# A change to a kernel

A Trainium2 kernel in Tile. Each change is traced through the code before it is run; then its result is given, and at the end why.

## The inputs

From the reference program:

~~~python
D_MODEL = 1024
BATCH = 1
SEQ = 256
DEPTH = 1
MEM_LEN = 256
CHUNK = 64
ML_HEADS = 4
ML_DV = D_MODEL // ML_HEADS
ML_DQK = ML_DV // 2
ML_QK_W = ML_HEADS * ML_DQK
ML_V_W = ML_HEADS * ML_DV
GDN_DK = 128
GDN_DV = 128
GDN_QK_HEADS = D_MODEL // GDN_DK
GDN_V_HEADS = 2 * GDN_QK_HEADS
GDN_QK_W = GDN_QK_HEADS * GDN_DK
GDN_V_W = GDN_V_HEADS * GDN_DV
GDN_CONV_CH = 2 * GDN_QK_W + GDN_V_W
CONV_K = 4
XA_HEADS = 4
XA_DH = D_MODEL // XA_HEADS
N_EXPERTS = 32
TOP_K = 4
D_EXPERT = D_MODEL
SWIGLU_LIMIT = 7.0
SWIGLU_ALPHA = 1.702
MOE_BLOCK = 256
DN_ALPHA = (2 * DEPTH) ** 0.25
DN_BETA = (8 * DEPTH) ** -0.25
LN_EPS = 1e-5
RMS_EPS = 1e-6
IN_SPLITS = (ML_QK_W, ML_QK_W, ML_V_W, ML_V_W, 2 * ML_HEADS,
             GDN_CONV_CH, GDN_V_W, GDN_V_HEADS, GDN_V_HEADS, D_MODEL, D_MODEL)
IN_W = sum(IN_SPLITS)
kernel_name = 'hybrid_mlstm_gdn_xattn_moe_deepnorm'
~~~

The reference program's inputs, by name, type and shape:

~~~text
x: float32 [1, 256, 1024]
mem: float32 [1, 256, 1024]
ln_in_g: float32 [1024]
ln_in_b: float32 [1024]
w_in: float32 [1, 1024, 11304]
ml_gate_bias: float32 [1, 8]
ml_norm_g: float32 [1, 1024]
gdn_conv_w: float32 [1, 4, 4096]
gdn_a_log: float32 [1, 16]
gdn_dt_bias: float32 [1, 16]
gdn_norm_g: float32 [1, 128]
w_branch_ml: float32 [1, 1024, 1024]
w_branch_gdn: float32 [1, 2048, 1024]
w_mix_out: float32 [1, 1024, 1024]
ln1_g: float32 [1, 1024]
ln1_b: float32 [1, 1024]
xa_wq: float32 [1, 1024, 1024]
xa_wk: float32 [1, 1024, 1024]
xa_wv: float32 [1, 1024, 1024]
xa_wo: float32 [1, 1024, 1024]
ln2_g: float32 [1, 1024]
ln2_b: float32 [1, 1024]
w_router: float32 [1, 1024, 32]
b_router: float32 [1, 32]
w_gu: float32 [1, 32, 1024, 2048]
b_gu: float32 [1, 32, 2048]
w_dn: float32 [1, 32, 1024, 1024]
b_dn: float32 [1, 32, 1024]
ln3_g: float32 [1, 1024]
ln3_b: float32 [1, 1024]
~~~

## The kernel

This version passes the check below. Parts that the changes do not touch are left out, as marked.

~~~python
from contextlib import ExitStack
import concourse.bass as bass
import concourse.tile as tile
from concourse import mybir
from concourse._compat import with_exitstack
F32 = mybir.dt.float32
F32R = mybir.dt.float32r
BF16 = mybir.dt.bfloat16
I32 = mybir.dt.int32
U32 = mybir.dt.uint32
AF = mybir.ActivationFunctionType
OP = mybir.AluOpType
AX = mybir.AxisListType
PSUM = bass.MemoryType.PSUM
DRAM = bass.MemoryType.DRAM
S = 256
D = 1024
KT = 8
CH = 64
NCH = S // CH
HQ = 8
HV = 16
MH = 4
NE = 32
CAP = 64
ALPHA = 2.0 ** 0.25
NEG = -1.0e30
RING1, RING2, RING3 = 6, 8, 6
RING = RING1 + RING2 + RING3
GM_AT = []
IY = 6
LN1Y = 1
GM_PRE = 3
MQ0, MK0, MV0, MO0, MIF0 = 0, 512, 1024, 2048, 3072
CV0, GZ0, GA0, GM0, GG0 = 3080, 7176, 9224, 9256, 10280
class Block:
    def __init__(self, w2d, r0, c0, x, tm=False, first=True, last=True, evac=None, before=None, after=None):
        self.w2d, self.r0, self.c0, self.x, self.tm = w2d, r0, c0, x, tm
        self.first, self.last, self.evac, self.before, self.after = first, last, evac, before, after
        self.ps, self.half_evac = None, None
@with_exitstack
def tile_layer(ctx: ExitStack, tc: tile.TileContext, A, out, stop=None):
# ... lines 43 to 47 left out
    const = ctx.enter_context(tc.tile_pool(name="const", bufs=1))
    keep = ctx.enter_context(tc.tile_pool(name="keep", bufs=1))
    dram = ctx.enter_context(tc.tile_pool(name="dram", bufs=1, space=DRAM))
    pctx = ctx.enter_context(ExitStack())
    psum = pctx.enter_context(tc.tile_pool(name="psum", bufs=1, space=PSUM))
    sm = ctx.enter_context(tc.tile_pool(name="small", bufs=2))
    rctx = ctx.enter_context(ExitStack())
    wpool = rctx.enter_context(tc.tile_pool(name="wpool", bufs=1, side="right"))
    actx = ctx.enter_context(ExitStack())
    act1 = actx.enter_context(tc.tile_pool(name="act1", bufs=6, side="right"))
    tmp = actx.enter_context(tc.tile_pool(name="tmp", bufs=9, side="right"))
    lctx = ctx.enter_context(ExitStack())
    act2 = lctx.enter_context(tc.tile_pool(name="act2", bufs=9))
    mk_pool = lctx.enter_context(tc.tile_pool(name="mix_small", bufs=1))
    def ps_proj(name):
        return psum.tile([128, 512], F32, name=name, tag="pp", bufs=3)
    def ps_misc(name):
        return psum.tile([128, 512], F32, name=name, tag="pt", bufs=5)
    def a1(shape, dt, name):
        return act1.tile(shape, dt, name=name, tag="a1")
    def a2(shape, dt, name):
        return act2.tile(shape, dt, name=name, tag="a2")
    def t2(shape, name, dt=F32):
        return tmp.tile(shape, dt, name=name, tag="t2")
    def bcast_row(dst, ap1d):
        nc.gpsimd.dma_start(dst, bass.AP(tensor=ap1d.tensor, offset=ap1d.offset, ap=[[0, 128], [1, D]]))
    def dump(t):
        nc.sync.dma_start(out[0].rearrange("(t p) d -> p t d", p=128), t)
    blocks = []
    sides = []
    def load(b):
        b.raw = wpool.tile([128, KT, 256], F32, name="w_raw", tag="w_raw", bufs=2)
        for kh in range(2):
            r0 = b.r0 + kh * 512
            nc.sync.dma_start(b.raw[:, 4 * kh:4 * kh + 4],
                              b.w2d[r0:r0 + 512, b.c0:b.c0 + 256].rearrange("(k p) c -> p k c", p=128))
        b.hi, b.lo = [], []
    def split_part(b, c):
        if b.tm:
            shape, raw = [128, 4, 256], b.raw[:, 4 * c:4 * c + 4]
        else:
            shape, raw = [128, KT, 128], b.raw[:, :, c * 128:(c + 1) * 128]
        sp = wpool.tile([128, 2] + shape[1:], F32R, name="w_sp", tag="w_sp", bufs=4)
        hi, lo = sp[:, 0], sp[:, 1]
        nc.scalar.copy(hi, raw)
        nc.vector.tensor_sub(lo, raw, hi)
        b.hi.append(hi)
        b.lo.append(lo)
    def half(b, c):
        xh, xl = b.x
        if b.ps is None:
            if b.last:
                b.ps = ps_proj("ps_proj").rearrange("p (c t) -> p c t", c=2)
            else:
                b.ps = [ps_proj("ps_proj0")[:, :256], ps_proj("ps_proj1")[:, :256]]
        cs = slice(c * 128, (c + 1) * 128)
        o = b.ps[c] if isinstance(b.ps, list) else b.ps[:, c]
        for k in range(KT):
            st, sp = b.first and k == 0, b.last and k == KT - 1
            if b.tm:
                wh, wl = b.hi[k // 4][:, k % 4], b.lo[k // 4][:, k % 4]
                nc.tensor.matmul(o, xh[:, k, cs], wh, start=st, stop=False, skip_group_check=True)
                nc.tensor.matmul(o, xh[:, k, cs], wl, start=False, stop=False, skip_group_check=True)
                nc.tensor.matmul(o, xl[:, k, cs], wh, start=False, stop=sp, skip_group_check=True)
            else:
                wh, wl = b.hi[c][:, k], b.lo[c][:, k]
                nc.tensor.matmul(o, wh, xh[:, k], start=st, stop=False, skip_group_check=True)
                nc.tensor.matmul(o, wh, xl[:, k], start=False, stop=False, skip_group_check=True)
                nc.tensor.matmul(o, wl, xh[:, k], start=False, stop=sp, skip_group_check=True)
    def step_sides():
        for g in list(sides):
            try:
                next(g)
            except StopIteration:
                sides.remove(g)
    def drain(g):
        if g in sides:
            for _ in g:
                pass
            sides.remove(g)
    def spawn(g):
        sides.append(g)
        try:
            next(g)
        except StopIteration:
            sides.remove(g)
        return g
    def run_blocks(seq, ahead=()):
        full = list(seq) + list(ahead)
        def get(i):
            return full[i] if i < len(full) else None
        prev = None
        for i, b in enumerate(seq):
            for c in range(2):
                if c == 0:
                    for j in (i, i + 1, i + 2):
                        nb = get(j)
                        if nb is not None and not hasattr(nb, "raw"):
                            load(nb)
                    while len(b.hi) < 2:
                        split_part(b, len(b.hi))
                nb = get(i + 1)
                if nb is not None and len(nb.hi) == c:
                    split_part(nb, c)
                if c == 0 and b.before:
                    b.before()
                if not b.first and c == 0:
                    b.ps = full[i - 1].ps if i else prev_ps
                half(b, c)
                if b.half_evac:
                    spawn(b.half_evac(b.ps[:, c], c))
                step_sides()
                if c == 0 and prev is not None and prev.last and prev.evac:
                    spawn(prev.evac(prev.ps))
                    prev = None
            prev = b
        if prev is not None and prev.evac:
            spawn(prev.evac(prev.ps))
    def evac_now(gen):
        for _ in gen:
            pass
    ident = const.tile([128, 128], F32, name="ident")
    imj = const.tile([128, 128], F32, name="imj")
    nc.gpsimd.iota(imj, pattern=[[1, 128]], base=0, channel_multiplier=-1, allow_small_or_imprecise_dtypes=True)
    nc.vector.tensor_scalar(ident, imj, 0.0, None, op0=OP.is_equal)
    ones = const.tile([128, 128], F32, name="ones")
    nc.vector.memset(ones, 1.0)
    eps_ln = const.tile([128, 1], F32, name="eps_ln")
    nc.vector.memset(eps_ln, 1e-5)
    eps_rms = const.tile([128, 1], F32, name="eps_rms")
    nc.vector.memset(eps_rms, 1e-6)
    mt = a1([128, 2, D], F32, "mem_t")
    for t in range(2):
        nc.sync.dma_start(mt[:, t], mem2[t * 128:(t + 1) * 128])
    hres = keep.tile([128, 2, D], F32, name="hres")
    gb_in = a2([128, 2, D], F32, "ln_in_gb")
    bcast_row(gb_in[:, 0], A["ln_in_g"])
    bcast_row(gb_in[:, 1], A["ln_in_b"])
    def ln_norm(gb, mv, split_t=False):
        sd = sm.tile([128, 2], F32, name="ln_sd")
        nc.scalar.activation(sd, mv[:, :, 1], AF.Sqrt, bias=eps_ln)
        rs = sm.tile([128, 2], F32, name="ln_rs")
        nc.vector.reciprocal(rs, sd)
        for t in range(2):
            nc.vector.scalar_tensor_tensor(hres[:, t], hres[:, t], mv[:, t, 0:1], gb[:, 0], op0=OP.subtract, op1=OP.mult)
            nc.vector.scalar_tensor_tensor(hres[:, t], hres[:, t], rs[:, t:t + 1], gb[:, 1], op0=OP.mult, op1=OP.add)
            yield
    def transpose_split(src, hi, lo):
        for kp in range(KT // 2):
            ps = ps_misc("ps_tr").rearrange("p (k t) -> p k t", k=2)
            for k in range(2):
                for t in range(2):
                    nc.tensor.transpose(ps[:, k, t * 128:(t + 1) * 128],
                                        src[:, t, (2 * kp + k) * 128:(2 * kp + k + 1) * 128], ident)
            nc.scalar.copy(hi[:, 2 * kp:2 * kp + 2], ps)
            nc.vector.tensor_sub(lo[:, 2 * kp:2 * kp + 2], ps, hi[:, 2 * kp:2 * kp + 2])
            yield
    def small_params():
        P = {}
        P["smif"] = mk_pool.tile([128, KT, 8], F32, name="smif")
        P["sgab"] = mk_pool.tile([128, KT, 32], F32, name="sgab")
        nc.gpsimd.dma_start(P["smif"], w_in[:, MIF0:MIF0 + 8].rearrange("(k p) c -> p k c", p=128))
        nc.gpsimd.dma_start(P["sgab"], w_in[:, GA0:GA0 + 32].rearrange("(k p) c -> p k c", p=128))
        rb = P["rb"] = mk_pool.tile([128, 2], F32, name="rb")
        nc.gpsimd.memset(rb, 0.0)
        def col(dst, ap, off, n, step):
            nc.gpsimd.dma_start(dst, bass.AP(tensor=ap.tensor, offset=ap.offset + off, ap=[[step, n], [1, 1]]))
# ... lines 215 to 225 left out
    P = small_params()
# ... lines 227 to 230 left out
    mask128 = mk_pool.tile([128, 128], F32, name="mask128")
    nc.vector.tensor_scalar(mask128, imj, 0.0, NEG, op0=OP.is_lt, op1=OP.mult)
    mask_t = mk_pool.tile([128, CH], F32, name="mask_t")
    mask_n = mk_pool.tile([128, CH], F32, name="mask_n")
    for par in range(2):
        q = slice(par * 64, par * 64 + 64)
        nc.vector.tensor_scalar(mask_t[q], imj[q, par * 64:par * 64 + 64], 0.0, NEG, op0=OP.is_lt, op1=OP.mult)
        nc.vector.tensor_scalar(mask_n[q], imj[q, par * 64:par * 64 + 64], 0.0, NEG, op0=OP.is_ge, op1=OP.mult)
    sel_m = mk_pool.tile([MH, MH, 128], F32, name="sel_m")
    nc.vector.tensor_copy(sel_m, ident[:MH, :MH][:, :, None].to_broadcast([MH, MH, 128]))
    sel_p = a2([16, HQ, 2, 64], F32, "sel_p")
    r16 = mk_pool.tile([16, 2, HQ], F32, name="r16")
    nc.vector.tensor_copy(r16, ident[:16, :16].rearrange("r (p h) -> r p h", p=2))
    nc.vector.tensor_copy(sel_p, r16.rearrange("r p h -> r h p")[:, :, :, None].to_broadcast([16, HQ, 2, 64]))
    rst = mk_pool.tile([96, 2, 3, HQ], F32, name="rst")
# ... lines 246 to 248 left out
    sgn = mk_pool.tile([128, 1], F32, name="sgn")
# ... lines 250 to 254 left out
    for par in range(2):
        nc.gpsimd.tensor_copy(wsm[:, :, 96 + 8 * par:104 + 8 * par], gab[:, :, 0, par])
        nc.gpsimd.tensor_copy(wsm[:, :, 32 + 8 * par:40 + 8 * par], gab[:, :, 1, par])
    hT_hi = a1([128, KT, S], F32R, "hT_hi")
    hT_lo = a1([128, KT, S], F32R, "hT_lo")
    memT_hi = a1([128, KT, S], F32R, "memT_hi")
    memT_lo = a1([128, KT, S], F32R, "memT_lo")
    kT_sp = a1([128, KT, S], F32, "kT_sp")
    kT_d = dram.tile([128, KT * S], F32, name="kT_d")
    C = {}
    def gen_ln_in():
        st = sm.tile([128, 2, 2, 6], F32, name="ln_st0")
        mv = sm.tile([128, 2, 2], F32, name="ln_mv0")
        for t in range(2):
            for i in range(2):
                nc.vector.bn_stats(st[:, t, i], hres[:, t, i * 512:(i + 1) * 512])
            nc.vector.bn_aggr(mv[:, t], st[:, t])
        yield
        yield from ln_norm(gb_in, mv)
        yield from transpose_split(hres, hT_hi, hT_lo)
    def ev_xk(u):
        def f(ps):
            nc.scalar.copy(kT_sp[:, 2 * u:2 * u + 2], ps)
            if u == 3:
                nc.gpsimd.dma_start(kT_d, kT_sp.rearrange("p k t -> p (k t)"))
            return
            yield
        return f
    def gen_rows():
        fac = mk_pool.tile([128, 1], F32, name="fac")
# ... lines 285 to 292 left out
        cw = C["cw"] = mk_pool.tile([128, 4, 32], F32, name="cw")
        nc.vector.tensor_copy(cw, pv[:, 0:128].rearrange("p (j t) -> p j t", j=4))
        ng = C["ng"] = mk_pool.tile([128, 9], F32, name="ng")
        nc.vector.tensor_copy(ng, pv[:, 128:137])
        yield
        ps = ps_misc("ps_small")
# ... lines 299 to 302 left out
        stack = C["stack"] = mk_pool.tile([96, S], F32, name="stack")
        nc.vector.memset(stack, 0.0)
        L = slice(64, 112)
        R = a2([128, 8, S], F32, "row_tmp")
# ... lines 307 to 318 left out
        nc.scalar.activation(sp_l[L], sp_w[L], AF.Ln)
        nc.vector.scalar_tensor_tensor(sp_u[L], sp_w[L], 1.0, sp_u[L], op0=OP.subtract, op1=OP.subtract)
        nc.vector.reciprocal(sp_w[L], sp_w[L])
        yield
        nc.vector.tensor_mul(sp_u[L], sp_u[L], sp_w[L])
# ... lines 324 to 338 left out
        mc = C["mc"] = mk_pool.tile([MH, S], F32, name="mc")
# ... lines 340 to 347 left out
        gcol = C["gcol"] = mk_pool.tile([128, NCH, 3, HQ], F32, name="gcol")
        nc.vector.tensor_copy(gcol, pg)
        edec = C["edec"] = mk_pool.tile([128, NCH, HQ], F32, name="edec")
        nc.vector.tensor_sub(edec, gcol[:, :, 2], gcol[:, :, 0])
        nc.scalar.activation(edec, edec, AF.Exp)
        egam = C["egam"] = mk_pool.tile([128, NCH, HQ], F32, name="egam")
# ... lines 354 to 364 left out
        egt = C["egt"] = mk_pool.tile([128, NCH, HV], F32, name="egt")
        nc.scalar.activation(egt, pe1, AF.Exp)
        mflo = C["mflo"] = mk_pool.tile([128, 2, MH], F32, name="mflo")
        nc.scalar.activation(mflo, pc[:, :, 1], AF.Exp, scale=-1.0)
        mcol = C["mcol"] = mk_pool.tile([128, 2, MH], F32, name="mcol")
        nc.vector.tensor_copy(mcol, pc[:, :, 0])
    def gen_decay():
# ... lines 372 to 376 left out
        for hp in range(4):
            pd = ps_misc("ps_dec").rearrange("p (h c i) -> p h c i", h=2, c=NCH)
            for k in range(2):
                nc.tensor.matmul(pd[:, k], sel_p[:, 2 * hp + k].rearrange("r a j -> r (a j)"), gam,
                                 start=True, stop=True)
            hs = slice(2 * hp, 2 * hp + 2)
            gc = gcol[:, :, 0, hs].rearrange("p c h -> p h c")
            nc.vector.tensor_tensor(e_t[:, hs], pd, gc[:, :, :, None].to_broadcast([128, 2, NCH, CH]), op=OP.subtract)
            ms = slice(8 * hp, 8 * hp + 8)
            nc.vector.scalar_tensor_tensor(en2[:, ms], et2[:, ms], -1.0, mask_n[:, None, :].to_broadcast([128, 8, CH]),
                                           op0=OP.mult, op1=OP.add)
            nc.vector.tensor_tensor(et2[:, ms], et2[:, ms], mask_t[:, None, :].to_broadcast([128, 8, CH]), op=OP.add)
            yield
        for hp in range(2):
            ms = slice(16 * hp, 16 * hp + 16)
            nc.scalar.activation(en2[:, ms], en2[:, ms], AF.Exp)
            nc.scalar.activation(et2[:, ms], et2[:, ms], AF.Exp)
    kq, vP, kdt = [], [], []
    ssk = mk_pool.tile([128, HQ, NCH], F32, name="ssk")
    ssq = mk_pool.tile([128, HQ, NCH], F32, name="ssq")
    b2 = mk_pool.tile([128, NCH, HQ], F32, name="b2")
    begam = mk_pool.tile([128, NCH, HQ], F32, name="begam")
    rbeta = mk_pool.tile([128, NCH, HQ], F32, name="rbeta")
    def conv_taps(ps, ch0):
        cw = C["cw"]
        y = t2([128, 2, S], "cv_y")
        for c in range(2):
            nc.scalar.activation(y[:, c], ps[:, c], AF.Copy, scale=cw[:, 3, ch0 + c:ch0 + c + 1])
        for j in range(1, 4):
            for c in range(2):
                nc.vector.scalar_tensor_tensor(y[:, c, j:], ps[:, c, :S - j], cw[:, 3 - j, ch0 + c:ch0 + c + 1],
                                               y[:, c, j:], op0=OP.mult, op1=OP.add)
        return y
    def ev_k(u, is_q):
        def f(ps):
            if not kq:
                for i in range(2):
                    kq.append(a2([128, 4, NCH, 2, CH], F32, f"kq{i}"))
                    kdt.append(a2([128, 4, NCH, 128], F32, f"kdt{i}"))
            y = conv_taps(ps, 2 * u + (0 if is_q else 8))
            yield
            kd = a1([128, 2, 8, 128], F32, "kdup")
            dup = kd[:, 0].rearrange("p (h c) (a i) -> p h c a i", h=2, a=2)
            nc.scalar.activation(dup.rearrange("p h c a i -> p (h c) a i"),
                                 y.rearrange("p h (c i) -> p (h c) i", i=CH)[:, :, None, :].to_broadcast([128, 8, 2, CH]),
                                 AF.Silu)
            g, h0 = u // 2, 2 * (u % 2)
            nc.gpsimd.tensor_copy(kq[g][:, h0:h0 + 2, :, int(is_q)].rearrange("p h c i -> p (h c) i"),
                                  dup[:, :, :, 0].rearrange("p h c i -> p (h c) i"))
            sq = kd[:, 1]
            nc.scalar.activation(sq, dup.rearrange("p h c a i -> p (h c) (a i)"), AF.Square)
            yield
            yield
            p = ps_misc("ps_sq")
            for m in range(8):
                nc.tensor.matmul(p[:, m:m + 1], sq[:, m], ones[:, 0:1], start=True, stop=True)
            nc.vector.tensor_copy((ssq if is_q else ssk)[:, 2 * u:2 * u + 2], p[:, 0:8].rearrange("p (h c) -> p h c", h=2))
            if is_q:
                return
            for hh in range(2):
                pk = ps_misc("ps_kt").rearrange("p (c d) -> p c d", c=NCH)
                for c in range(NCH):
                    nc.tensor.transpose(pk[:, c], dup[:, hh, c].rearrange("p a i -> p (a i)"), ident)
                for c in range(NCH):
                    nc.scalar.activation(kdt[g][:, h0 + hh, c], pk[:, c], AF.Copy,
                                         scale=C["edec"][:, c, 2 * u + hh:2 * u + hh + 1])
                yield
        return f
    def gen_kk():
        e_t, e_n, gcol = C["e_t"], C["e_n"], C["gcol"]
        t = sm.tile([128, NCH, HQ], F32, name="b2_t")
# ... lines 448 to 465 left out
    def gen_inv():
        a_n = C["e_n"]
        an2 = a_n.rearrange("p h c j -> p (h c) j")
        a_d = dram.tile([4, 32, 32, 32], F32, name="a_d")
# ... lines 470 to 479 left out
        for _ in range(4):
# ... lines 481 to 492 left out
        xt_d = dram.tile([4, 32, 32, 32], F32, name="xt_d")
        x_d = dram.tile([2, 32, 32, 32], F32, name="x_d")
# ... lines 495 to 504 left out
        for _ in range(IY):
# ... lines 506 to 525 left out
    def ev_v(u):
        def f(ps):
            if not vP:
                for i in range(2):
                    vP.append(a2([128, 4, NCH, 128], F32, f"vP{i}"))
            y = conv_taps(ps, 16 + 2 * u)
            yield
            vt = t2([128, NCH, 2, CH], "v_t")
            nc.scalar.activation(vt.rearrange("p c a i -> p a c i"), y.rearrange("p a (c i) -> p a c i", i=CH), AF.Silu)
            yield
            yield
            pv = ps_misc("ps_vt").rearrange("p (c d) -> p c d", c=NCH)
            for c in range(NCH):
                nc.tensor.transpose(pv[:, c], vt[:, c].rearrange("p a i -> p (a i)"), ident)
            for c in range(NCH):
                nc.scalar.activation(vP[u // 4][:, u % 4, c], pv[:, c], AF.Copy, scale=rbeta[:, c, u:u + 1])
            C["v_done"] = C.get("v_done", 0) + 1
        return f
    oss = mk_pool.tile([128, NCH, HQ], F32, name="oss")
    def gen_scan():
        x_t = C["x_t"].rearrange("p (h c) i -> p h c i", h=HQ)
        attn = C["e_t"]
        egam, egt = C["egam"], C["egt"]
        st = a2([128, HQ, 2, 128], F32, "state")
        for c in range(NCH):
            V = {}
            def key_state(g):
                gs = slice(4 * g, 4 * g + 4)
                p = ps_misc("ps_ks").rearrange("p (h d) -> p h d", h=4)
                for k in range(4):
                    for par in range(2):
                        nc.tensor.matmul(p[par * 64:par * 64 + 64, k], kq[g][:, k, c, 0], st[:, 4 * g + k, par],
                                         start=True, stop=True)
                t1 = t2([128, 4, 128], "sc_t")
                nc.vector.tensor_mul(t1, p, begam[:, c, gs][:, :, None].to_broadcast([128, 4, 128]))
                nc.vector.tensor_sub(vP[g][:, :, c], vP[g][:, :, c], t1)
            def solve(g):
                gs = slice(4 * g, 4 * g + 4)
                p = ps_misc("ps_vn").rearrange("p (h d) -> p h d", h=4)
                for k in range(4):
                    for par in range(2):
                        q = slice(par * 64, par * 64 + 64)
                        nc.tensor.matmul(p[q, k], x_t[q, 4 * g + k, c], vP[g][q, k, c], start=True, stop=True)
                V[g] = t2([128, 4, 128], "vn")
                nc.scalar.copy(V[g], p)
                if c:
                    p = ps_misc("ps_qs").rearrange("p (h d) -> p h d", h=4)
                    for k in range(4):
                        for par in range(2):
                            nc.tensor.matmul(p[par * 64:par * 64 + 64, k], kq[g][:, k, c, 1], st[:, 4 * g + k, par],
                                             start=True, stop=True)
                    nc.vector.tensor_mul(vP[g][:, :, c], p, egam[:, c, gs][:, :, None].to_broadcast([128, 4, 128]))
            def update(g):
                gs = slice(4 * g, 4 * g + 4)
                if c + 1 < NCH:
                    if c:
                        nc.vector.tensor_mul(st[:, gs], st[:, gs],
                                             egt[:, c, 8 * g:8 * g + 8].rearrange("p (h a) -> p h a", a=2)[:, :, :, None]
                                             .to_broadcast([128, 4, 2, 128]))
                    for par in range(2):
                        q = slice(par * 64, par * 64 + 64)
                        p = ps_misc("ps_ds").rearrange("p (h d) -> p h d", h=4)
                        for k in range(4):
                            nc.tensor.matmul(p[:, k], kdt[g][q, k, c], V[g][q, k], start=True, stop=True)
                        if c:
                            nc.vector.tensor_add(st[:, gs, par], st[:, gs, par], p)
                        else:
                            nc.vector.tensor_copy(st[:, gs, par], p)
            def output(g):
                gs = slice(4 * g, 4 * g + 4)
                o = vP[g][:, :, c]
                p = ps_misc("ps_o").rearrange("p (h d) -> p h d", h=4)
                for k in range(4):
                    for par in range(2):
                        q = slice(par * 64, par * 64 + 64)
                        nc.tensor.matmul(p[q, k], attn[q, 4 * g + k, c], V[g][q, k], start=True, stop=True)
                if c:
                    nc.vector.tensor_add(o, o, p)
                else:
                    nc.vector.tensor_copy(o, p)
                osq = t2([128, 4, 128], "o_sq")
# ... lines 607 to 621 left out
        t = sm.tile([128, NCH, HQ], F32, name="os_t")
        nc.vector.tensor_scalar(t, ssq.rearrange("p h c -> p c h"), 128e-6, 128e-12, op0=OP.mult, op1=OP.add)
        nc.vector.scalar_tensor_tensor(t, oss, 1.0 / 128.0, t, op0=OP.mult, op1=OP.add)
        nc.scalar.activation(t, t, AF.Sqrt)
        nc.vector.reciprocal(t, t)
        oT = C["oT"] = [a2([128, KT, S], F32, f"oT{g}") for g in range(2)]
        for g in range(2):
# ... lines 629 to 637 left out
    M = {}
    def ev_mqk(u):
        def f(ps):
            if "qk" not in M:
                M["qk"] = a1([128, 2, MH, S], F32, "mqk")
            nc.scalar.activation(M["qk"][:, u // 2, 2 * (u % 2):2 * (u % 2) + 2], ps, AF.Copy,
                                 scale=1.0 if u < 2 else 128.0 ** -0.5)
            return
            yield
        return f
    def ev_mv(u):
        def f(ps):
            if "v" not in M:
                M["v"] = a1([128, 2, MH, 256], F32, "mvt")
            nc.scalar.copy(M["v"][:, :, u], ps)
            return
            yield
        return f
    def gen_mlstm():
        mqk, mvt, mc, mcol, mflo = M["qk"], M["v"], C["mc"], C["mcol"], C["mflo"]
        hm = M["h"] = a1([128, 2, D], F32, "hm")
        v4 = mk_pool.tile([128, 3, MH, 2], F32, name="ml_v")
        E = {}
# ... lines 661 to 674 left out
        def values(hd):
# ... lines 676 to 678 left out
            for t in range(2):
                pj = [e[:, 0:128]] if t == 0 else [e[:, 128:256], e[:, 256:384]]
                for jt, p in enumerate(pj):
                    nc.tensor.matmul(pn[:, t], p, mvt[:, jt, hd], start=jt == 0, stop=jt == t)
# ... lines 683 to 686 left out
            nc.vector.tensor_max(d, d, mflo[:, :, hd])
            nc.vector.reciprocal(d, d)
            for t in range(2):
                nc.scalar.activation(hm[:, t, hd * 256:(hd + 1) * 256], pn[:, t], AF.Copy, scale=v4[:, 0, hd, t:t + 1])
# ... lines 691 to 700 left out
        yield
        nc.scalar.activation(v4[:, 2], v4[:, 1], AF.Sqrt, bias=eps_rms, scale=1.0 / 256.0)
        nc.vector.reciprocal(v4[:, 2], v4[:, 2])
        for hd in range(MH):
            for t in range(2):
                hh = hm[:, t, hd * 256:(hd + 1) * 256]
                nc.vector.tensor_scalar(hh, hh, v4[:, 2, hd, t:t + 1], None, op0=OP.mult)
    def ev_gm(u):
        def f(ps):
            if "gm" not in M:
                M["gm"] = a1([128, KT, S], F32, "gm")
            nc.scalar.activation(M["gm"][:, 2 * u:2 * u + 2], ps, AF.Sigmoid)
            return
            yield
        return f
    def ev_mo(u):
        def f(ps):
            drain(M["gen"])
            if "hT" not in M:
                M["hT"] = (a1([128, KT, S], F32R, "hmT_hi"), a1([128, KT, S], F32R, "hmT_lo"))
            hi, lo = M["hT"]
            hm, ng = M["h"], C["ng"]
            sg = t2([128, 2, S], "gate_s")
            nc.scalar.activation(sg, ps, AF.Sigmoid)
            yield
            p = ps_misc("ps_hmT").rearrange("p (k t) -> p k t", k=2)
            for k in range(2):
                for t in range(2):
                    nc.tensor.transpose(p[:, k, t * 128:(t + 1) * 128],
                                        hm[:, t, (2 * u + k) * 128:(2 * u + k + 1) * 128], ident)
            for k in range(2):
                nc.vector.scalar_tensor_tensor(sg[:, k], p[:, k], ng[:, 2 * u + k:2 * u + k + 1], sg[:, k],
                                               op0=OP.mult, op1=OP.mult)
            ks = slice(2 * u, 2 * u + 2)
            nc.scalar.copy(hi[:, ks], sg)
            nc.vector.tensor_sub(lo[:, ks], sg, hi[:, ks])
        return f
    def ev_yml(u):
        def f(ps):
            m = M["gm"][:, 2 * u:2 * u + 2]
            nc.vector.tensor_mul(m, m, ps)
            return
            yield
        return f
    og = []
    def ev_gz(u):
        def f(ps):
            drain(C["scan"])
            if len(og) <= u // 4:
                og.append((a2([128, KT, S], F32R, f"og_hi{u // 4}"), a2([128, KT, S], F32R, f"og_lo{u // 4}")))
            sg = t2([128, 2, S], "gate_s")
            nc.scalar.activation(sg, ps, AF.Silu)
            hi, lo = og[u // 4]
            ks = slice(2 * (u % 4), 2 * (u % 4) + 2)
            nc.vector.tensor_mul(sg, sg, C["oT"][u // 4][:, ks])
            yield
            nc.scalar.copy(hi[:, ks], sg)
            nc.vector.tensor_sub(lo[:, ks], sg, hi[:, ks])
# ... lines 759 to 761 left out
    def ev_gg(u):
        def f(ps):
            gg_s[u] = t2([128, 2, S], "gg_s")
            nc.scalar.activation(gg_s[u], ps, AF.Sigmoid)
            return
            yield
        return f
    def ev_yg(u):
        def f(ps):
            if not mT:
                mT.extend([a1([128, KT, S], F32R, "mT_hi"), a1([128, KT, S], F32R, "mT_lo")])
            sg = gg_s[u]
            ks = slice(2 * u, 2 * u + 2)
            for c in range(2):
                nc.vector.tensor_mul(sg[:, c], sg[:, c], ps[c])
            nc.vector.tensor_add(sg, sg, M["gm"][:, ks])
            nc.scalar.copy(mT[0][:, ks], sg)
            nc.vector.tensor_sub(mT[1][:, ks], sg, mT[0][:, ks])
            return
            yield
        return f
    LN = {}
    def ev_res(which, u, normed=None):
        def f(ps, t):
            if which not in LN:
                LN[which] = (sm.tile([128, 2, 4, 6], F32, name=f"ln_st{which}"), sm.tile([128, 2, 4], F32, name=f"ln_mv{which}"))
            st, mv = LN[which]
            cs = slice(u * 256, (u + 1) * 256)
            nc.vector.scalar_tensor_tensor(hres[:, t, cs], hres[:, t, cs], ALPHA, ps, op0=OP.mult, op1=OP.add)
            nc.vector.bn_stats(st[:, t, u], hres[:, t, cs])
            if u == 3:
                nc.vector.bn_aggr(mv[:, t, 0:2], st[:, t])
                nc.scalar.activation(mv[:, t, 2:3], mv[:, t, 1:2], AF.Sqrt, bias=eps_ln)
                nc.vector.reciprocal(mv[:, t, 3:4], mv[:, t, 2:3])
                nc.vector.tensor_scalar(hres[:, t], hres[:, t], mv[:, t, 0:1], mv[:, t, 3:4], op0=OP.subtract, op1=OP.mult)
                if normed:
                    normed(t)
            return
            yield
        return f
    xh = (hT_hi, hT_lo)
    wbm, wbg = A["w_branch_ml"][0], A["w_branch_gdn"][0]
    seq = [Block(A["xa_wk"][0], 0, u * 256, (memT_hi, memT_lo), evac=ev_xk(u)) for u in range(4)]
    conv = []
    for u, is_q in ((0, 1), (1, 1), (0, 0), (2, 1), (1, 0), (3, 1), (2, 0), (3, 0)):
        conv.append(Block(w_in, 0, CV0 + (0 if is_q else 1024) + u * 256, xh, evac=ev_k(u, bool(is_q))))
    side_m = ([Block(w_in, 0, MQ0 + u * 256, xh, evac=ev_mqk(u)) for u in range(4)] +
              [Block(w_in, 0, MV0 + u * 256, xh, tm=True, evac=ev_mv(u)) for u in range(4)])
    for u in range(8):
        conv.append(Block(w_in, 0, CV0 + 2048 + u * 256, xh, evac=ev_v(u)))
        conv.append(side_m[u])
        if u in GM_AT:
            conv.append(Block(w_in, 0, GM0 + GM_AT.index(u) * 256, xh, evac=ev_gm(GM_AT.index(u))))
    gm_b = [Block(w_in, 0, GM0 + u * 256, xh, evac=ev_gm(u)) for u in range(len(GM_AT), 4)]
    ph2 = gm_b[:GM_PRE] + [Block(w_in, 0, MO0 + u * 256, xh, evac=ev_mo(u)) for u in range(4)] + gm_b[GM_PRE:]
    yml = [Block(wbm, 0, u * 256, None, evac=ev_yml(u)) for u in range(4)]
    gz = [Block(w_in, 0, GZ0 + u * 256, xh, evac=ev_gz(u)) for u in range(8)]
    br = []
    for u in range(4):
        br.append(Block(w_in, 0, GG0 + u * 256, xh, evac=ev_gg(u)))
        br.append(Block(wbg, 0, u * 256, None, last=False))
        br.append(Block(wbg, 1024, u * 256, None, first=False, evac=ev_yg(u)))
    mix = [Block(A["w_mix_out"][0], 0, u * 256, None, tm=True) for u in range(4)]
    for u in range(4):
        mix[u].half_evac = ev_res(1, u)
    load(seq[0])
    for t in range(2):
        nc.sync.dma_start(hres[:, t], x2[t * 128:(t + 1) * 128])
    for _ in transpose_split(mt, memT_hi, memT_lo):
        pass
    for c in range(2):
        split_part(seq[0], c)
    g_ln = spawn(gen_ln_in())
    run_blocks(seq, conv[:2])
    drain(g_ln)
    g_rows = spawn(gen_rows())
    conv[0].before = None
    def start_kk():
        def g():
            yield from gen_kk()
            yield from gen_inv()
            while C.get("v_done", 0) < HQ:
                yield
            yield from gen_scan()
        C["scan"] = spawn(g())
    conv[10].before = start_kk
    def start_decay():
        spawn(gen_decay())
    conv[5].before = start_decay
    run_blocks(conv, ph2[:2])
    for g in list(sides):
        if g is not C["scan"]:
            drain(g)
    M["gen"] = spawn(gen_mlstm())
    run_blocks(ph2, yml[:2])
    for g in list(sides):
        if g is not C["scan"]:
            drain(g)
    for b in yml:
# ... lines 861 to 864 left out
        drain(g)
    for u in range(4):
        br[3 * u + 1].x = og[0]
        br[3 * u + 2].x = og[1]
    run_blocks(br, mix[:2])
    for g in list(sides):
        drain(g)
    for b in mix:
        b.x = mT
    XA = {}
    def gen_mem2():
        mt2 = a1([128, 2, D], F32, "mem_t2")
        nc.gpsimd.dma_start(mt2, mem2.rearrange("(t p) d -> p t d", p=128))
        XA["m_hi"] = a1([128, KT, S], F32R, "memT2_hi")
        XA["m_lo"] = a1([128, KT, S], F32R, "memT2_lo")
        gb1 = XA["gb1"] = a1([128, 2, D], F32, "ln1_gb")
        bcast_row(gb1[:, 0], A["ln1_g"])
        bcast_row(gb1[:, 1], A["ln1_b"])
        for _ in range(3):
            yield
        yield from transpose_split(mt2, XA["m_hi"], XA["m_lo"])
    g_mem = spawn(gen_mem2())
    xv_b = [Block(A["xa_wv"][0], 0, u * 256, None, tm=True) for u in range(4)]
    xq_b = [Block(A["xa_wq"][0], 0, u * 256, None) for u in range(4)]
    wo_b = [Block(A["xa_wo"][0], 0, u * 256, None, tm=True) for u in range(4)]
    for u in range(4):
        wo_b[u].half_evac = ev_res(2, u)
    run_blocks(mix, xv_b[:2])
    drain(g_mem)
    for g in list(sides):
        drain(g)
    for b in xv_b:
        b.x = (XA["m_hi"], XA["m_lo"])
    lctx.close()
    late = ctx.enter_context(tc.tile_pool(name="late", bufs=1, reuse_waits="tile"))
    ring1 = ctx.enter_context(tc.tile_pool(name="ring1", bufs=RING1, reuse_waits="tile"))
    xctx = ctx.enter_context(ExitStack())
    xa2 = xctx.enter_context(tc.tile_pool(name="xa2", bufs=3, reuse_waits="tile"))
    def ax(shape, dt, name):
        return xa2.tile(shape, dt, name=name, tag="ax")
    W = {"n": 0, "pool2": None, "t": {}}
    def load_expert_tile():
# ... lines 907 to 912 left out
        if r < RING1:
            w = ring1.tile([128, 2 * D], F32, name="ew1", tag="ew1")
        elif r < RING1 + RING2:
            w = W["pool2"].tile([128, 2 * D], F32, name="ew2", tag="ew2")
        elif r < RING1 + RING2 + 2:
            w = wpool.tile([128, 2 * D], F32, name="ew3", tag="w_raw", bufs=2)
        else:
            w = wpool.tile([128, 2 * D], F32, name="ew4", tag="w_sp", bufs=4)
        if i < 8:
            nc.sync.dma_start(w, A["w_gu"][0, e, i * 128:(i + 1) * 128, :])
        else:
            k = i - 8
            nc.sync.dma_start(w.rearrange("p (k c) -> p k c", k=2),
                              A["w_dn"][0, e, k * 256:(k + 1) * 256, :].rearrange("(k p) c -> p k c", p=128))
        W["t"][e, i] = w
    gbr = late.tile([32, 128], F32, name="gbr")
    for i, nm in enumerate(("ln1_g", "ln1_b", "ln2_g", "ln2_b")):
        nc.gpsimd.dma_start(gbr[8 * i:8 * i + 8], A[nm].rearrange("o (k p) -> (o k) p", p=128))
    gbc = late.tile([128, 32], F32, name="gbc")
    wr = late.tile([128, KT, NE], F32, name="wr")
    nc.gpsimd.dma_start(wr, A["w_router"][0].rearrange("(k p) e -> p k e", p=128))
    br = late.tile([128, 1], F32, name="br")
    nc.gpsimd.memset(br, 0.0)
    nc.gpsimd.dma_start(br[0:NE], A["b_router"].rearrange("o e -> e o"))
    bgu = late.tile([128, 512], F32, name="bgu")
    for g in range(4):
        nc.gpsimd.dma_start(bgu[g * 32:(g + 1) * 32], A["b_gu"][0, :, g * 512:(g + 1) * 512])
    bdn = late.tile([64, 512], F32, name="bdn")
    for g in range(2):
        nc.gpsimd.dma_start(bdn[g * 32:(g + 1) * 32], A["b_dn"][0, :, g * 512:(g + 1) * 512])
    io32 = late.tile([128, NE], F32, name="io32")
    nc.gpsimd.iota(io32, pattern=[[1, NE]], base=0, channel_multiplier=0, allow_small_or_imprecise_dtypes=True)
    io64 = late.tile([128, CAP], F32, name="io64")
    nc.gpsimd.iota(io64, pattern=[[1, CAP]], base=0, channel_multiplier=0, allow_small_or_imprecise_dtypes=True)
    tri = late.tile([128, 128], BF16, name="tri")
    nc.vector.tensor_scalar(tri, imj, 0.0, None, op0=OP.is_gt)
    ones_b = late.tile([128, 128], BF16, name="ones_b")
    nc.vector.memset(ones_b, 1.0)
    def affine_col(dst, src, k, on_act, c0=16):
        g, b = gbc[:, c0 + k:c0 + k + 1], gbc[:, c0 + 8 + k:c0 + 9 + k]
        if on_act:
            nc.scalar.activation(dst, src, AF.Identity, bias=b, scale=g)
        else:
            nc.vector.tensor_scalar(dst, src, g, b, op0=OP.mult, op1=OP.add)
    def gen_ln1():
        pg2 = ps_misc("ps_g2")
        nc.tensor.transpose(pg2[:, :32], gbr, ident[:32, :32])
        nc.vector.tensor_copy(gbc, pg2[:, :32])
        hi = XA["h_hi"] = a1([128, KT, S], F32R, "h1T_hi")
        lo = XA["h_lo"] = a1([128, KT, S], F32R, "h1T_lo")
        for _ in range(LN1Y):
            yield
        for kp in range(KT // 2):
            ps = ps_misc("ps_tr").rearrange("p (k t) -> p k t", k=2)
            for t in range(2):
                for k in range(2):
                    nc.tensor.transpose(ps[:, k, t * 128:(t + 1) * 128],
                                        hres[:, t, (2 * kp + k) * 128:(2 * kp + k + 1) * 128], ident)
            h = t2([128, 2, S], "h1T")
            for k in range(2):
                affine_col(h[:, k], ps[:, k], 2 * kp + k, bool(k), 0)
            nc.scalar.copy(hi[:, 2 * kp:2 * kp + 2], h)
            nc.vector.tensor_sub(lo[:, 2 * kp:2 * kp + 2], h, hi[:, 2 * kp:2 * kp + 2])
            yield
        kT = XA["kT"] = a1([128, KT, S], F32, "kT")
        nc.gpsimd.dma_start(kT.rearrange("p k t -> p (k t)"), kT_d)
        gb1 = XA["gb1"]
        for t in range(2):
            yield
            nc.vector.tensor_mul(hres[:, t], hres[:, t], gb1[:, 0])
            yield
            nc.vector.tensor_add(hres[:, t], hres[:, t], gb1[:, 1])
    def ev_xv(u):
        def f(ps):
            if "v" not in XA:
                XA["v"] = a1([128, 2, D], F32, "xv")
            nc.scalar.copy(XA["v"][:, :, u * 256:(u + 1) * 256], ps)
            return
            yield
        return f
    def attention(hd, q):
        kT = XA["kT"]
        if "o" not in XA:
            XA["o"] = (ax([128, KT, S], F32R, "xoT_hi"), ax([128, KT, S], F32R, "xoT_lo"))
        pss = ps_misc("ps_xs").rearrange("p (t m) -> p t m", t=2)
        pb = t2([128, 2, S], "x_p")
        v4 = sm.tile([128, 2, 4], F32, name="x_v")
# ... lines 1000 to 1004 left out
        for t in range(2):
            nc.scalar.activation(pb[:, t], pss[:, t], AF.Exp, bias=v4[:, t, 0:1], accum_out=v4[:, t, 1:2])
        nc.vector.reciprocal(v4[:, :, 2], v4[:, :, 1])
        for t in range(2):
            nc.vector.tensor_scalar(pb[:, t], pb[:, t], v4[:, t, 2:3], None, op0=OP.mult)
# ... lines 1010 to 1018 left out
        for d in range(2):
            for m in range(2):
                c0 = hd * 256 + d * 128
                nc.tensor.matmul(po[:, d], XA["v"][:, m, c0:c0 + 128], pT[:, m], start=m == 0, stop=m == 1)
        ks = slice(2 * hd, 2 * hd + 2)
        nc.scalar.copy(XA["o"][0][:, ks], po)
        nc.vector.tensor_sub(XA["o"][1][:, ks], po, XA["o"][0][:, ks])
    def ev_xq(u):
        def f(ps):
            q = t2([128, 2, S], "x_q")
            nc.scalar.activation(q, ps, AF.Copy, scale=1.0 / 16.0)
            yield
            yield from attention(u, q)
        return f
    for u in range(4):
        xv_b[u].evac = ev_xv(u)
        xq_b[u].evac = ev_xq(u)
    def fetch():
        if W["n"] < RING1:
            load_expert_tile()
    def fetch2():
        while W["n"] < RING1 + RING2:
            load_expert_tile()
    for b in xv_b + xq_b:
        b.before = fetch
    wo_b[1].before = fetch2
    g_ln1 = spawn(gen_ln1())
    run_blocks(xv_b[:3], xq_b[:2])
    while "kT" not in XA:
        next(g_ln1)
    for b in xq_b:
        b.x = (XA["h_hi"], XA["h_lo"])
    run_blocks(xq_b, xv_b[3:] + wo_b[:1])
    run_blocks(xv_b[3:], wo_b[:2])
    for g in list(sides):
        drain(g)
    for b in wo_b:
        b.x = XA["o"]
    while W["n"] < RING1:
        load_expert_tile()
    if stop == "h1":
        dump(hres)
        return
    actx.close()
    W["pool2"] = ring2 = ctx.enter_context(tc.tile_pool(name="ring2", bufs=RING2, side="right", reuse_waits="tile"))
    run_blocks(wo_b)
    while W["n"] < RING:
        load_expert_tile()
    z = hres
    h2T = ax([128, KT, S], F32, "h2T")
    for kp in range(KT // 2):
        ps = ps_misc("ps_h2T").rearrange("p (k t) -> p k t", k=2)
# ... lines 1071 to 1080 left out
    lgT = sm.tile([128, S], F32, name="lgT", bufs=1)
# ... lines 1082 to 1087 left out
    moe = ctx.enter_context(tc.tile_pool(name="moe", bufs=1, reuse_waits="tile"))
    mt2 = ctx.enter_context(tc.tile_pool(name="moe_tmp", bufs=6, reuse_waits="tile"))
    psum = ctx.enter_context(tc.tile_pool(name="psum2", bufs=1, space=PSUM, reuse_waits="tile"))
    def m2(shape, name, dt=F32):
        return mt2.tile(shape, dt, name=name, tag="t2")
    def ps_x(name):
        return psum.tile([128, 512], F32, name=name, tag="px", bufs=2)
    def ps_gu(name):
        return psum.tile([128, 512], F32, name=name, tag="pgu", bufs=2)
    pacc = [[psum.tile([128, 512], F32, name=f"pacc{t}{n}") for n in range(2)] for t in range(2)]
    lg = moe.tile([128, 2, NE], F32, name="lg")
    nc.vector.tensor_reduce(lg, pl2.rearrange("p t g e -> p t e g"), axis=AX.X, op=OP.add)
    top = moe.tile([128, 2, 8], F32, name="top")
    tix = moe.tile([128, 2, 8], U32, name="tix")
# ... lines 1102 to 1104 left out
    tif = moe.tile([128, 2, 8], F32, name="tif")
    nc.vector.tensor_copy(tif, tix)
    oh4 = moe.tile([128, 2, 4, NE], F32, name="oh4")
# ... lines 1108 to 1110 left out
    rtd = moe.tile([128, 2, NE], F32, name="rtd")
    nc.vector.tensor_reduce(rtd, oh4.rearrange("p t k e -> p t e k"), axis=AX.X, op=OP.add)
    rtb = moe.tile([128, 2, NE], BF16, name="rtb")
# ... lines 1114 to 1120 left out
    pos = moe.tile([128, 2, NE], F32, name="pos")
    nc.vector.scalar_tensor_tensor(pos, pp[:, 0:2], 1.0, rtd, op0=OP.add, op1=OP.mult)
    nc.vector.tensor_scalar(pos, pos, -1.0, None, op0=OP.add)
    EB = 2
    XG = {}
    def gather(b):
        oh = mt2.tile([128, 2, EB, CAP], F32, name="oh", tag="oh", bufs=2)
# ... lines 1128 to 1131 left out
        xg = mt2.tile([128, KT, EB, CAP], F32, name="xg", tag="xg", bufs=2)
# ... lines 1133 to 1142 left out
    cnt = moe.tile([128, NE], F32, name="cnt")
    nc.vector.tensor_copy(cnt, pp[:, 2])
    gather(0)
    w4 = moe.tile([128, 2, 4], F32, name="w4")
    wsum = moe.tile([128, 2, 2], F32, name="wsum")
    nc.vector.tensor_tensor(w4, top[:, :, 0:4], top[:, :, 0:1].to_broadcast([128, 2, 4]), op=OP.subtract)
    nc.scalar.activation(w4, w4, AF.Exp)
    nc.vector.tensor_reduce(wsum[:, :, 0], w4, axis=AX.X, op=OP.add)
    nc.vector.reciprocal(wsum[:, :, 1], wsum[:, :, 0])
    nc.vector.tensor_mul(w4, w4, wsum[:, :, 1:2].to_broadcast([128, 2, 4]))
    for t in range(2):
        nc.vector.tensor_mul(oh4[:, t], oh4[:, t], w4[:, t][:, :, None].to_broadcast([128, 4, NE]))
    gate = moe.tile([128, 2, NE], F32, name="gate")
    nc.vector.tensor_reduce(gate, oh4.rearrange("p t k e -> p t e k"), axis=AX.X, op=OP.add)
    ov = moe.tile([128, NE], F32, name="ov")
    nc.vector.tensor_scalar(ov, cnt, float(CAP), None, op0=OP.is_gt)
    zr32 = moe.tile([128, NE], F32, name="zr32")
    nc.vector.memset(zr32, 0.0)
    rank = moe.tile([128, NE], F32, name="rank")
    nc.vector.tensor_tensor_scan(rank, zr32, ov, 0.0, op0=OP.add, op1=OP.add)
    nov = moe.tile([1, 1], I32, name="nov")
    nc.vector.tensor_copy(nov, rank[0:1, NE - 1:NE])
    gov = moe.tile([128, 2, NE], F32, name="gov")
    nc.vector.scalar_tensor_tensor(gov, pos, float(CAP), gate, op0=OP.is_ge, op1=OP.mult)
    def expert_biases():
# ... lines 1168 to 1174 left out
        for t in range(2):
            for n in range(2):
                q = slice(n * 32, n * 32 + 32)
                nc.tensor.matmul(pacc[t][n], gT[q, t * 128:(t + 1) * 128], bdn[q], start=True, stop=False,
                                 skip_group_check=True)
    def swiglu(pg, pu):
        g = m2([128, 512], "sw_g")
        nc.vector.tensor_scalar(g, pg, 7.0, None, op0=OP.min)
        sg = m2([128, 512], "sw_s")
        nc.scalar.activation(sg, g, AF.Sigmoid, scale=1.702)
        u = m2([128, 512], "sw_u")
        nc.vector.tensor_scalar(u, pu, 7.0, -7.0, op0=OP.min, op1=OP.max)
        nc.vector.scalar_tensor_tensor(g, u, 1.0, g, op0=OP.add, op1=OP.mult)
        nc.vector.tensor_mul(g, g, sg)
        return g
    def combine(e, ct, y):
        for t in range(2):
            for n in range(2):
                q = slice(n * 64, n * 64 + 64)
                nc.tensor.matmul(pacc[t][n], ct[q, t * 128:(t + 1) * 128], y[q], start=False, stop=e == NE - 1,
                                 skip_group_check=True)
    def overflow(acc, ovt, brow, ovw):
        hT, aT = ovt[:, 0], ovt[:, 1]
        cur = moe.tile([128, 1], F32, name="cur")
        nc.vector.memset(cur, 1.0)
        sel = moe.tile([128, NE], F32, name="ov_sel")
        gc = moe.tile([128, 4], F32, name="ov_gc")
        scr = moe.tile([128, NE], F32, name="ov_scr")
        eid = moe.tile([1, 1], I32, name="ov_eid")
# ... lines 1204 to 1252 left out
    def expert(e):
# ... lines 1254 to 1257 left out
        og = mt2.tile([128, 2, 2, CAP], F32, name="ohg", tag="t1", bufs=3)
# ... lines 1259 to 1290 left out
        ct = mt2.tile([128, S], F32, name="ct", tag="t1", bufs=3)
        nc.vector.tensor_copy(ct, pc[:, :S])
        py = ps_x("ps_y")
# ... lines 1294 to 1301 left out
    for e in range(NE):
        while W["n"] < min(NE * 12, 12 * (e + 1) + RING):
            load_expert_tile()
        if e == NE - 1:
            acc = ring1.tile([128, 2, D], F32, name="acc", tag="ew1")
            gb2 = ring1.tile([128, 2, D], F32, name="ln2_gb", tag="ew1")
            bcast_row(gb2[:, 0], A["ln2_g"])
            bcast_row(gb2[:, 1], A["ln2_b"])
            gb3 = ring2.tile([128, 2, D], F32, name="ln3_gb", tag="ew2")
# ... lines 1311 to 1315 left out
            ovt = ring2.tile([128, 2, KT, 128], F32, name="ov_t", tag="ew2")
            brow = ring2.tile([128, 2 * D], F32, name="ov_b", tag="ew2")[0:1]
            ovw = [ring2.tile([128, 2 * D], F32, name="ov_w", tag="ew2") for _ in range(2)]
# ... lines 1319 to 1325 left out
    st3 = moe.tile([128, 2, 2, 6], F32, name="ln_st3")
    mv3 = moe.tile([128, 2, 2], F32, name="ln_mv3")
    sd3 = moe.tile([128, 2], F32, name="ln_sd3")
# ... lines 1329 to 1338 left out
_INS = ['x', 'mem', 'ln_in_g', 'ln_in_b', 'w_in', 'ml_gate_bias', 'ml_norm_g', 'gdn_conv_w', 'gdn_a_log',
# ... lines 1340 to 1342 left out
def kernel(**inputs):
# ... lines 1344 to 1350 left out
    for name in _INS:
        a = _np.ascontiguousarray(inputs[name])
        arrays[f"in_{name}_dram"] = a
        aps[name] = nc.dram_tensor(f"in_{name}_dram", a.shape, _mybir.dt.from_np(a.dtype), kind="ExternalInput").ap()
    out = nc.dram_tensor("out_0_dram", (1, S, D), _mybir.dt.from_np(_np.dtype("float32")), kind="ExternalOutput").ap()
# ... lines 1356 to 1360 left out
~~~

## The check

Each version is built for the chip and then run in the instruction-level simulator with its race detector on. The run must end, and the outputs must be finite and agree with the reference within bounds. A version can fail by a data race, a semaphore race, a deadlock, NaN or inf, wrong values, a read of memory that it has not written, or a refusal by the build. The simulator fills memory that was never written with NaN and refuses most reads of bytes that still belong to an earlier tile. Tile gives a tile its slot at its first write; tiles of one tag take their slots in the order in which the code first writes them, while other ready work may be reordered; a deadlock over slots is found when the kernel is built.

## Change 1, to the kernel above

~~~diff
--- before.py
+++ after.py
@@ -96,7 +96,7 @@
     def half(b, c):
         xh, xl = b.x
         if b.ps is None:
-            if b.last:
+            if b.last and not b.half_evac:
                 b.ps = ps_proj("ps_proj").rearrange("p (c t) -> p c t", c=2)
             else:
                 b.ps = [ps_proj("ps_proj0")[:, :256], ps_proj("ps_proj1")[:, :256]]
@@ -155,7 +155,7 @@
                     b.ps = full[i - 1].ps if i else prev_ps
                 half(b, c)
                 if b.half_evac:
-                    spawn(b.half_evac(b.ps[:, c], c))
+                    b.half_evac(b.ps[c], c)
                 step_sides()
                 if c == 0 and prev is not None and prev.last and prev.evac:
                     spawn(prev.evac(prev.ps))
@@ -781,23 +781,26 @@
             yield
         return f
     LN = {}
-    def ev_res(which, u, normed=None):
-        def f(ps, t):
+    def ev_res(which, u):
+        def f(ps, t=slice(0, 2)):
             if which not in LN:
                 LN[which] = (sm.tile([128, 2, 4, 6], F32, name=f"ln_st{which}"), sm.tile([128, 2, 4], F32, name=f"ln_mv{which}"))
-            st, mv = LN[which]
             cs = slice(u * 256, (u + 1) * 256)
             nc.vector.scalar_tensor_tensor(hres[:, t, cs], hres[:, t, cs], ALPHA, ps, op0=OP.mult, op1=OP.add)
-            nc.vector.bn_stats(st[:, t, u], hres[:, t, cs])
-            if u == 3:
-                nc.vector.bn_aggr(mv[:, t, 0:2], st[:, t])
-                nc.scalar.activation(mv[:, t, 2:3], mv[:, t, 1:2], AF.Sqrt, bias=eps_ln)
-                nc.vector.reciprocal(mv[:, t, 3:4], mv[:, t, 2:3])
-                nc.vector.tensor_scalar(hres[:, t], hres[:, t], mv[:, t, 0:1], mv[:, t, 3:4], op0=OP.subtract, op1=OP.mult)
-                if normed:
-                    normed(t)
+            for i in (range(2) if u < 3 else [t]):
+                nc.vector.bn_stats(LN[which][0][:, i, u], hres[:, i, cs])
             return
             yield
+        return f
+    def ev_norm(which):
+        def f(ps, t):
+            for _ in ev_res(which, 3)(ps, t):
+                pass
+            st, mv = LN[which]
+            nc.vector.bn_aggr(mv[:, t, 0:2], st[:, t])
+            nc.scalar.activation(mv[:, t, 2:3], mv[:, t, 1:2], AF.Sqrt, bias=eps_ln)
+            nc.vector.reciprocal(mv[:, t, 3:4], mv[:, t, 2:3])
+            nc.vector.tensor_scalar(hres[:, t], hres[:, t], mv[:, t, 0:1], mv[:, t, 3:4], op0=OP.subtract, op1=OP.mult)
         return f
     xh = (hT_hi, hT_lo)
     wbm, wbg = A["w_branch_ml"][0], A["w_branch_gdn"][0]
@@ -821,9 +824,8 @@
         br.append(Block(w_in, 0, GG0 + u * 256, xh, evac=ev_gg(u)))
         br.append(Block(wbg, 0, u * 256, None, last=False))
         br.append(Block(wbg, 1024, u * 256, None, first=False, evac=ev_yg(u)))
-    mix = [Block(A["w_mix_out"][0], 0, u * 256, None, tm=True) for u in range(4)]
-    for u in range(4):
-        mix[u].half_evac = ev_res(1, u)
+    mix = [Block(A["w_mix_out"][0], 0, u * 256, None, tm=True, evac=ev_res(1, u) if u < 3 else None) for u in range(4)]
+    mix[3].half_evac = ev_norm(1)
     load(seq[0])
     for t in range(2):
         nc.sync.dma_start(hres[:, t], x2[t * 128:(t + 1) * 128])
@@ -877,18 +879,14 @@
         nc.gpsimd.dma_start(mt2, mem2.rearrange("(t p) d -> p t d", p=128))
         XA["m_hi"] = a1([128, KT, S], F32R, "memT2_hi")
         XA["m_lo"] = a1([128, KT, S], F32R, "memT2_lo")
-        gb1 = XA["gb1"] = a1([128, 2, D], F32, "ln1_gb")
-        bcast_row(gb1[:, 0], A["ln1_g"])
-        bcast_row(gb1[:, 1], A["ln1_b"])
         for _ in range(3):
             yield
         yield from transpose_split(mt2, XA["m_hi"], XA["m_lo"])
     g_mem = spawn(gen_mem2())
     xv_b = [Block(A["xa_wv"][0], 0, u * 256, None, tm=True) for u in range(4)]
     xq_b = [Block(A["xa_wq"][0], 0, u * 256, None) for u in range(4)]
-    wo_b = [Block(A["xa_wo"][0], 0, u * 256, None, tm=True) for u in range(4)]
-    for u in range(4):
-        wo_b[u].half_evac = ev_res(2, u)
+    wo_b = [Block(A["xa_wo"][0], 0, u * 256, None, tm=True, evac=ev_res(2, u) if u < 3 else None) for u in range(4)]
+    wo_b[3].half_evac = ev_norm(2)
     run_blocks(mix, xv_b[:2])
     drain(g_mem)
     for g in list(sides):
@@ -976,7 +974,11 @@
             yield
         kT = XA["kT"] = a1([128, KT, S], F32, "kT")
         nc.gpsimd.dma_start(kT.rearrange("p k t -> p (k t)"), kT_d)
-        gb1 = XA["gb1"]
+        gb1 = ax([128, 2, D], F32, "ln1_gb")
+        bcast_row(gb1[:, 0], A["ln1_g"])
+        bcast_row(gb1[:, 1], A["ln1_b"])
+        for _ in range(6):
+            yield
         for t in range(2):
             yield
             nc.vector.tensor_mul(hres[:, t], hres[:, t], gb1[:, 0])
~~~

### Trace

1. The diff in order.
- `half`: blocks with `half_evac` now take two `pp` PSUM tiles (a list) instead of one split tile.
- `run_blocks`: `spawn(b.half_evac(b.ps[:, c], c))` becomes the plain call `b.half_evac(b.ps[c], c)`.
- `ev_res`: `t` defaults to `slice(0, 2)`; it does the residual add on `hres` and `bn_stats` into `LN[which][0]`. The aggregate and normalise lines leave it.
- `ev_norm`: new; runs `ev_res(which, 3)`, then `bn_aggr`, Sqrt, reciprocal and the normalise of `hres[:, t]`.
- `mix` and `wo_b`: blocks 0 to 2 get `evac=ev_res(...)`; block 3 gets `half_evac=ev_norm(...)`.
- `gen_mem2`: the `ln1_gb` tile (tag `a1`) and its two row DMAs are removed.
- `gen_ln1`: `ln1_gb` comes from `ax` (pool `xa2`, 3 slots), with two row DMAs and six yields before its use.

2. Are the two PSUM tiles of `half` legal, and is `b.ps[c]` the right shape? For `mix[3]`, `b.ps = [ps_proj("ps_proj0")[:, :256], ps_proj("ps_proj1")[:, :256]]`, and `o = b.ps[c] if isinstance(b.ps, list)` picks `[128, 256]`. The tile-major matmul writes 128 by 256 fp32, 1 KiB of a 2 KiB bank. For c=0, `st` is true at k=0 and `sp` true at k=7. `ev_norm` receives `[128, 256]`, which matches `hres[:, t, 768:1024]`. Shapes agree.

3. Can tag `pp` with 3 slots lock up? Block 2 holds one slot; block 3 first-writes `ps_proj0` at half 0 and `ps_proj1` at half 1. Block 1's slot is free after its evacuation, issued during block 2. So at block 3 half 0 two slots are in use, and at half 1 a third is needed. That is available, and block 2's evacuation precedes half 1 in the code anyway. Three slots suffice.

4. Does calling `ev_norm`'s `f` without `spawn` execute it? `f` in `ev_norm` has no `yield`, so it is an ordinary function and the call runs its body. Inside, `for _ in ev_res(which, 3)(ps, t): pass` drives the generator to its `return`. With u = 3, `[t]` gives one `bn_stats` for that row half. For u < 3 the evacuation goes through `spawn(prev.evac(prev.ps))`, whose first `next` runs the whole body, because the `return` comes before the `yield`. So both run at the point where they are called.

5. Shapes for u < 3: `hres[:, slice(0,2), cs]` is `[128, 2, 256]`, and `ps` from `.rearrange("p (c t) -> p c t", c=2)` is `[128, 2, 256]`. With `tm`, half c holds tokens c*128 onwards, so c is the token tile. `bn_stats` runs for i = 0 and 1 into `[:, i, u]`. VectorE has one PSUM tensor input here, which the Trainium skill allows (at most one). Good.

6. In which order do the evacuations run over `run_blocks(mix, xv_b[:2])`? The loop body, per c, is: `half(b, c)`; then `if b.half_evac: b.half_evac(b.ps[c], c)`; then `step_sides()`; then `if c == 0 and prev is not None and prev.last and prev.evac: spawn(prev.evac(prev.ps))`.
- i = 0: prev is None; no half_evac. After c = 1, prev = mix[0].
- i = 1, c = 0: half, then mix[0]'s evacuation: adds columns 0 to 255 and writes stats `[:, 0:2, 0]`.
- i = 2, c = 0: half, then mix[1]'s evacuation: columns 256 to 511, stats `[:, :, 1]`. prev = mix[2].
- i = 3, c = 0: `half(mix[3], 0)`, then `ev_norm(1)` with t = 0, and only afterwards mix[2]'s evacuation.
So the question: what does `ev_norm` at t = 0 find in `st[:, 0, 2]`?

7. Who writes `st[:, 0, 2]` before that read? `LN[1][0]` is created on first use, `sm.tile([128, 2, 4, 6], ...)`. Its writers are `nc.vector.bn_stats(LN[which][0][:, i, u], ...)` only. At i = 3, c = 0 those issued are u = 0 and u = 1 (both i), and u = 3 for i = 0. The u = 2 write sits in mix[2]'s evacuation, which the code reaches after `nc.vector.bn_aggr(mv[:, t, 0:2], st[:, t])`. `st[:, 0]` covers all four groups, 24 values per partition, of which the six of group 2 have no writer yet. No memset touches the tile.

8. Could Tile reorder so that the write comes first? Dependences follow program order: the later `bn_stats` into `[:, 0, 2]` is a write after the `bn_aggr` read and must wait for it. `hres[:, 0, 512:768]` is likewise normalised first and gets its residual add afterwards. Both are VectorE instructions that Tile orders. So the read before the write is certain on every schedule.

9. Was this order harmless in the earlier code? There each half of blocks 0 to 3 had its own `half_evac`, so u = 2 was complete in stats before block 3 began. Deferring u < 3 to `evac` placed them one half-block later, past the immediate call. At i = 3, c = 1 the u = 2 group is present, so t = 1 is sound; only t = 0 suffers.

10. Do the remaining hunks add an earlier fault? `wo_b` repeats the ordering fault with `which` = 2, later. For `ln1_gb` in `ax`: requests are `ln1_gb`, `xoT_hi`, `xoT_lo`, then `h2T`; each is 8 KiB per partition and there are 3 slots. `h2T` waits for the release of `ln1_gb`, whose last reader, the `tensor_add` in `gen_ln1`, is drained before `wo_b`. `xa2` is open when `gen_ln1` spawns, after `lctx.close()`. `while "kT" not in XA: next(g_ln1)` still ends, since `kT` is assigned before the new yields. No fault there, and one fewer `a1` tile eases that tag.

11. The value read is memory of the `small` pool that this kernel has not written, which the simulator fills with NaN. A NaN mean or variance and wrong values would be consequences of that read; the read itself comes first. The ordering in step 6 is fixed by printed lines. The forecast is therefore failure by a read of unwritten memory at the first `bn_aggr` of `mix[3]`, t = 0, with NaN further on as the alternative label.

Verdict before the run: it reads memory that it has not written, or goes out of bounds (chance of passing: 3 in 100).

### Result

The version read memory that it had not written, or went out of bounds.

~~~text
RuntimeError: Attempt to read data for sbuf tensor ln_st1_5443 (id: 356) accessed memory that's partially uninitialized
~~~

## Trying a fix

Steps 6 and 7 found this fault: `ln_st1` in the message is `LN[1][0]`, and its partly uninitialized bytes are group 2 of `st[:, 0]`. The repair must put the pending evacuation before `half_evac` in `run_blocks`, which mends `mix` and `wo_b` together.

~~~diff
--- before.py
+++ after.py
@@ -155,10 +155,10 @@
                     b.ps = full[i - 1].ps if i else prev_ps
                 half(b, c)
-                if b.half_evac:
-                    b.half_evac(b.ps[c], c)
                 step_sides()
                 if c == 0 and prev is not None and prev.last and prev.evac:
                     spawn(prev.evac(prev.ps))
                     prev = None
+                if b.half_evac:
+                    b.half_evac(b.ps[c], c)
             prev = b
         if prev is not None and prev.evac:
~~~

Block 2's residual add and both its `bn_stats` now precede `ev_norm` at t = 0, so all four groups are written and columns 512 to 767 are added before the normalise. Blocks without `half_evac` keep their order. At most three `pp` tiles are needed at once, against three slots. The remaining risk is a fault hidden behind the first, such as the `xa2` slot now taken by `ln1_gb`; its last reader is drained before `h2T`, so that risk is small. Chance of passing: 91 in 100.

The patched version passed the check.

The pass confirms that issuing the pending evacuation first cures the fault; the patched version was not run on a chip. The change stays whole: deferred evacuations for `u < 3`, immediate `ev_norm` for block 3. What is given up is that the call now also follows `step_sides()` in the code, which the fault did not require. `mix` and `wo_b` share the line and need no further mending, though no run tested either alone.

## Why change 1 failed

The deciding rule is program order in the code, with the simulator's check on reads of unwritten memory: dependences follow that order, so no schedule puts a later-issued write ahead of the read. Before the change, all four `mix` blocks used `half_evac`, and no `evac` was pending when block 3 began.

On a chip (not run) the code would still aggregate stale bytes and normalise columns 512 to 767 of t = 0 before their residual add, so results would be wrong.

The trace in hindsight. Steps 6 and 7 decided it, and the runs bear them out.

Step 9 is false in one phrase: "placed them one half-block later". That holds for t = 1, which moves from block 2, c = 1 to block 3, c = 0. For t = 0, the half that fails, the move is from block 2, c = 0 to block 3, c = 0, two half-blocks.

The recounts of 24 values, three `pp` slots and 8 KiB per `ax` tile hold. The second fault that step 10 named, in `wo_b`, goes through the same `run_blocks` line, so the patched version does not have it. The pass also covers the `ln1_gb` move, in the simulator only. The deciding finding rested on no left-out lines; step 10's list of `ax` requests takes it that the left-out lines make none.

To carry over. When some blocks of a software-pipelined loop switch from an immediate per-half callback to a deferred evacuation, run the loop at the first block that still uses the immediate one, and check that the previous block's deferred writes are issued before its reads.
